# A change to a kernel

A Trainium2 kernel in Tile. Each change is traced through the code before it is run; then its result is given, and at the end why.

## The inputs

From the reference program:

~~~python
D_MODEL = 1024
BATCH = 1
SEQ = 128
DEPTH = 2
DEC_BATCH = 1
DEC_SEQ = 1024
PAST_LEN = 128
GRID_W = 64
N_MIXERS = 2
N_A = (DEPTH + 1) // 2
N_B = DEPTH // 2
HG_HEADS = 8
HG_DK = D_MODEL // HG_HEADS
HG_DV = D_MODEL // HG_HEADS
SCAN_CHUNK = 64
MIX_CHUNK = 128
ROWS_PER_CHUNK = MIX_CHUNK // GRID_W
CM_GROUPS = 8
CM_GROUP_W = D_MODEL // CM_GROUPS
D_FF = 4 * D_MODEL
N_MOD = 6
EPS = 1e-6
kernel_name = "hybrid_hgrn2_chunkmlp_diffusion_step"
_first_inputs = setup_inputs
_narrow_inputs = setup_inputs
~~~

The reference program's inputs, by name, type and shape:

~~~text
x_prompt: float32 [1, 128, 1024]
x_sample: float32 [1, 1024, 1024]
state_hgrn: float32 [1, 1, 2, 8, 128, 128]
c: float32 [1, 1024]
c_ctx: float32 [1024]
ada_w: float32 [2, 1024, 6144]
ada_b: float32 [2, 6144]
norm_mix_g: float32 [2, 1024]
norm_mlp_g: float32 [2, 1024]
mlp_w1: float32 [2, 1024, 4096]
mlp_w2: float32 [2, 4096, 1024]
hgrn_w_in: float32 [1, 1024, 5120]
hgrn_lb_logits: float32 [2, 2, 1024]
hgrn_onorm_g: float32 [1, 8, 128]
hgrn_w_out: float32 [1, 1024, 1024]
cm_w_in: float32 [1, 1024, 2048]
cm_ln_g: float32 [1, 1024]
cm_ln_b: float32 [1, 1024]
cm_w_s: float32 [1, 8, 128, 128]
cm_b_s: float32 [1, 8, 128]
cm_w_out: float32 [1, 1024, 1024]
final_norm_g: float32 [1024]
~~~

## The kernel

This version passes the check below. Parts that the changes do not touch are left out, as marked.

~~~python
from contextlib import ExitStack
import concourse.bass as bass
import concourse.tile as tile
from concourse import mybir
from concourse._compat import with_exitstack
F32 = mybir.dt.float32
F32R = mybir.dt.float32r
U8 = mybir.dt.uint8
AF = mybir.ActivationFunctionType
ALU = mybir.AluOpType
PSUM = bass.MemoryType.PSUM
EPS = 1e-6
T = 1152
NC = 9
TB = 384
NTB = 3
KD = 8
V_NORM_MIX = 0
V_NORM_MLP = 16
V_FINAL = 32
V_LN_G = 40
V_LN_B = 48
V_ONORM = 56
V_LOGIT = 64
V_COND = 96
V_ADA_B = 112
V_COLS = 208
def cut(t, off, dims):
    a = t[:]
    return bass.AP(a.tensor, a.offset + off, [list(a.ap[0])] + [list(d) for d in dims])
# ... lines 31 to 55 left out
):
    nc = tc.nc
    const = ctx.enter_context(tc.tile_pool(name="const", bufs=1))
    big = ctx.enter_context(tc.tile_pool(name="big", bufs=1))
    wpool = ctx.enter_context(tc.tile_pool(name="wpool", bufs=2))
    scr = ctx.enter_context(tc.tile_pool(name="scr", bufs=4))
    psum = ctx.enter_context(tc.tile_pool(name="psum", bufs=4, space=PSUM))
    vec_sb = const.tile([128, V_COLS], F32, name="vec_sb")
    nc.sync.dma_start(out=vec_sb, in_=vecs)
    id_sb = const.tile([128, 128], F32, name="id_sb")
    sel_sb = const.tile([128, 6], F32, name="sel_sb")
    pick = const.tile([128, 4], F32R, name="pick")
    mask_sb = const.tile([128, 5, 32], U8, name="mask_sb")
    ones_d = const.tile([128, 128], F32, name="ones_d")
    ones_h = const.tile([128, 128], F32, name="ones_h")
    eps_sb = const.tile([128, 1], F32, name="eps_sb")
    sc32 = const.tile([128, KD, 32], F32, name="sc32")
    sgc = const.tile([128, KD, 2], F32, name="sgc")
    mod = const.tile([128, 2, 48, 2], F32, name="mod")
    amod = const.tile([128, 4, KD, 2], F32, name="amod")
    lb = const.tile([128, 16], F32, name="lb")
    oml = const.tile([128, 16], F32, name="oml")
    lbm = const.tile([128, 16], F32, name="lbm")
# ... lines 79 to 86 left out
    def alloc_x():
        for k in range(KD):
            t = big.tile([128, T], F32, tag="X", name=f"x{k}", bufs=KD)
            xtiles[k] = t
    def ptile(name):
        return big.tile([128, TB], F32R, tag="P", name=name, bufs=48)
    def stile(name, n=TB):
        return scr.tile([128, n], F32, tag="s", name=name)
    def zps(name):
        return psum.tile([128, TB], F32, tag="z", name=name)
    def gps(name):
        return psum.tile([128, TB], F32, tag="g", name=name, bufs=3)
    def ranges(j):
        return [(0, 128, 0), (128, TB, 1)] if j == 0 else [(0, TB, 1)]
    def tbs(j):
        return slice(j * TB, (j + 1) * TB)
    specs = []
# ... lines 104 to 106 left out
    for part in range(2):
        for p in range(4):
            specs.append((w_out[part, p], [2, 4, 128], nc.vector if part == 0 else nc.gpsimd))
    def mlp_specs(l):
        for b in range(8):
            for n in range(4):
                specs.append((w1[l, 4 * b + n], [KD, 128], nc.gpsimd if b == 0 else nc.vector))
            for p in range(4):
                specs.append((w2[l, b, p], [2, 4, 128], nc.gpsimd if b == 7 else nc.vector))
# ... lines 116 to 124 left out
    wextra = []
    wrot = [0]
    raws = {}
    whl = {}
    wstate = {"load": 0, "split": 0, "use": 0}
    def w_load():
        i = wstate["load"]
        if i >= len(specs):
            return
        src, shape, _ = specs[i]
        raw = wpool.tile([128] + shape, F32, tag="raw", name="wraw", bufs=2)
        nc.sync.dma_start(out=raw, in_=src)
        raws[i] = raw
        wstate["load"] += 1
    def w_split():
        i = wstate["split"]
        if i >= len(specs):
            return
        if wstate["load"] <= i:
            w_load()
        _, shape, eng = specs[i]
        if wextra:
            wrot[0] = (wrot[0] + 1) % 4
            pool, sfx = (wextra[0], "x") if wrot[0] < 2 else (wpool, "")
        else:
            pool, sfx = wpool, ""
        raw = raws.pop(i)
        hi = pool.tile([128] + shape, F32R, tag="wh" + sfx, name="whi")
        lo = pool.tile([128] + shape, F32R, tag="wl" + sfx, name="wlo")
        nc.scalar.activation(hi, raw, AF.Copy)
        eng.tensor_tensor(out=lo, in0=raw, in1=hi.bitcast(F32), op=ALU.subtract)
        whl[i] = (hi, lo)
        wstate["split"] += 1
        while wstate["load"] < min(len(specs), wstate["split"] + (2 if wextra else 1)):
            w_load()
    def w_next():
        i = wstate["use"]
        wstate["use"] += 1
        while wstate["split"] <= i:
            w_split()
        return whl.pop(i)
    def w_ahead(depth=None):
        d = depth if depth is not None else (3 if wextra else 1)
        n = 0
        while wstate["split"] < wstate["use"] + d and n < 2:
            w_split()
            n += 1
    def mm3(ps, wh, wl, act, n, k0=0, k1=None):
        for k in range(k0, n if k1 is None else k1):
            ah, al = act(k)
            nc.tensor.matmul(ps, wh(k), ah, start=(k == 0), stop=False)
            nc.tensor.matmul(ps, wh(k), al, start=False, stop=False)
            nc.tensor.matmul(ps, wl(k), ah, start=False, stop=(k == n - 1))
    def mm_k(ps, w, act):
        mm3(ps, lambda k: w[0][:, k, :], lambda k: w[1][:, k, :], act, KD)
    def mm_p(ps, w, n2, act):
        mm3(ps, lambda k: w[0][:, n2, k, :], lambda k: w[1][:, n2, k, :], act, 4)
    def split(dst_h, dst_l, src, eng):
        nc.scalar.activation(dst_h, src, AF.Copy)
        eng.tensor_tensor(out=dst_l, in0=src, in1=dst_h.bitcast(F32), op=ALU.subtract)
    ada_pool = [wpool, "raw", 2]
    def ada_load(l, s, k0, per):
        pool, tag, bufs = ada_pool
        raw = pool.tile([128, per, 512], F32, tag=tag, name="adar", bufs=bufs)
        kp, k2 = divmod(k0, 2)
        nc.sync.dma_start(out=raw, in_=ada_w[s, kp, :, k2:k2 + per, :])
        return raw
    def ada_gen(slabs, depth=1, tag="n", per=2):
        todo = [(l, s, k0) for l, s in slabs for k0 in range(0, KD, per)]
        bufs = 1 if tag == "n" else 3
        ahead = [ada_load(*t, per) for t in todo[:depth]]
        ps = None
        for i, (l, s, k0) in enumerate(todo):
            yield
            if k0 == 0:
                ps = psum.tile([128, 512], F32, tag=tag, name="adaps", bufs=bufs)
            raw = ahead.pop(0)
            for k2 in range(per):
                kk = k0 + k2
                g = kk % 4
                nc.tensor.matmul(ps[32 * g:32 * g + 32, :], sc32[:, kk, :], raw[:, k2, :],
                                 start=(kk < 4), stop=(kk >= 4))
            if i + depth < len(todo):
                ahead.append(ada_load(*todo[i + depth], per))
            if k0 + per == KD:
                sbs = []
                for hf in range(2):
                    sb = stile("adas", 256)
                    nc.scalar.activation(sb, ps[:, hf * 256:(hf + 1) * 256], AF.Copy)
                    sbs.append(sb)
                yield
                pt = psum.tile([128, 4, 2], F32, tag=tag, name="adapt", bufs=bufs)
                for q in range(4):
                    nc.tensor.matmul(pt[:, q, :], sbs[q // 2][:, (q % 2) * 128:(q % 2 + 1) * 128], sel_sb[:, 0:2],
                                     start=True, stop=True)
                c0 = V_ADA_B + 48 * l + 4 * s
                nc.vector.tensor_tensor(out=mod[:, l, 4 * s:4 * s + 4, :], in0=pt,
                                        in1=vec_sb[:, c0:c0 + 4].unsqueeze(2).to_broadcast([128, 4, 2]), op=ALU.add)
    def ada_vec(l, s0, per, load, bc_tile, part):
        n = 48 - s0
        todo = [(qt, g) for qt in range(4) for g in range(n // per)]
        ahead = [load(*t) for t in todo[:2 // per or 1]]
        bc = None
        for i, (qt, g) in enumerate(todo):
            if g == 0:
                bc = bc_tile()
                for hf in range(2):
                    row = stile("row", 256)
                    nc.sync.dma_start(out=row, in_=crow[qt, hf].to_broadcast([128, 256]))
                    b = bc[:, hf * 256:(hf + 1) * 256]
                    yield
                    nc.scalar.activation(b, row, AF.Sigmoid)
                    nc.vector.tensor_tensor(out=b, in0=b, in1=row, op=ALU.mult)
            raw = ahead.pop(0)
            for p in range(per):
                if p % 2 == 0:
                    yield
                s = s0 + per * g + p
                for c in range(2):
                    acc = mod[:, l, s, c:c + 1] if qt == 0 else part[:, s - s0, c:c + 1]
                    junk = psum.tile([128, 256], F32, tag="g", name="junk", bufs=3)
                    nc.vector.scalar_tensor_tensor(out=junk, in0=raw[:, p], scalar=1.0,
                                                   in1=bc[:, c * 256:(c + 1) * 256],
                                                   op0=ALU.mult, op1=ALU.mult, accum_out=acc)
            j = i + (2 // per or 1)
            if j < len(todo):
                ahead.append(load(*todo[j]))
            if g == n // per - 1:
                c0 = V_ADA_B + 48 * l + s0
                add = part if qt else vec_sb[:, c0:c0 + n].unsqueeze(2).to_broadcast([128, n, 2])
                nc.vector.tensor_tensor(out=mod[:, l, s0:], in0=mod[:, l, s0:], in1=add, op=ALU.add)
    def ada_vec0():
        def load(qt, g):
            raw = wpool.tile([128, 4, 256], F32, tag="raw", name="adav", bufs=2)
            nc.sync.dma_start(out=raw, in_=ada_w0[qt, g])
            return raw
        def bc_tile():
            return psum.tile([128, 512], F32, tag="n", name="bc", bufs=1)
        return ada_vec(0, 16, 4, load, bc_tile, mod[:, 1, 16:, :])
    def ada_vec1(pool):
        part = pool.tile([128, 48, 2], F32, name="part")
        def load(qt, s):
            raw = pool.tile([128, 1, 256], F32, tag="ada", name="adav", bufs=2)
            nc.sync.dma_start(out=raw, in_=ada_w1[qt, s])
            return raw
        def bc_tile():
            return pool.tile([128, 512], F32, tag="bc", name="bc", bufs=1)
        return ada_vec(1, 0, 1, load, bc_tile, part)
    def make_a(i, k0=0, k1=KD):
        l, sub = divmod(i, 2)
        sc = mod[:, l, 24 * sub + 8 + k0:24 * sub + 8 + k1, :]
        g0 = (V_NORM_MIX if sub == 0 else V_NORM_MLP) + 8 * l
        g = vec_sb[:, g0 + k0:g0 + k1].unsqueeze(2).to_broadcast([128, k1 - k0, 2])
        nc.vector.scalar_tensor_tensor(out=amod[:, i, k0:k1], in0=sc, scalar=1.0, in1=g, op0=ALU.add, op1=ALU.mult)
    accs = {}
    sq_pool = [scr, "s", 4]
    def sq_step(j, k, eng=None):
        xs = xtiles[k][:, tbs(j)]
        if j not in accs:
            acc = scr.tile([128, TB], F32, tag="acc", name="acc", bufs=1)
            nc.scalar.activation(acc, xs, AF.Square)
            accs[j] = acc
        else:
            p, tag, n = sq_pool
            sq = p.tile([128, TB], F32, tag=tag, name="sq", bufs=n)
            nc.scalar.activation(sq, xs, AF.Square)
            (eng or (nc.vector if k == 7 else nc.gpsimd)).tensor_tensor(out=accs[j], in0=accs[j], in1=sq, op=ALU.add)
    rstds = {}
    def rms_fin(j, pool=None):
        ss = psum.tile([128, TB], F32, tag="n", name="ss", bufs=1)
        nc.tensor.matmul(ss, ones_d, accs.pop(j), start=True, stop=True)
        r = (pool or scr).tile([128, TB], F32, tag="rstd", name="rstd", bufs=1)
        nc.scalar.activation(r, ss, AF.Sqrt, bias=eps_sb[:, 0:1])
        nc.vector.reciprocal(r, r)
        rstds[j] = r
    H = {}
    def norm_a(i, j, k):
# ... lines 302 to 305 left out
        t = stile("nt")
        hh = ptile("hh")
        for a, b, c in ranges(j):
            sl = slice(j * TB + a, j * TB + b)
            av = amod[:, i, k, c:c + 1]
            bv = mod[:, l, 24 * sub + k, c:c + 1]
            nc.vector.scalar_tensor_tensor(out=t[:, a:b], in0=xtiles[k][:, sl], scalar=av, in1=r[:, a:b],
                                           op0=ALU.mult, op1=ALU.mult)
            nc.scalar.activation(hh[:, a:b], t[:, a:b], AF.Identity, bias=bv)
        return t, hh
    def norm_b(i, j, k, t, hh):
        l, sub = divmod(i, 2)
        hl = ptile("hl")
        for a, b, c in ranges(j):
            bv = mod[:, l, 24 * sub + k, c:c + 1]
            nc.vector.scalar_tensor_tensor(out=hl[:, a:b], in0=t[:, a:b], scalar=bv,
                                           in1=hh[:, a:b].bitcast(F32), op0=ALU.add, op1=ALU.subtract)
        H[k, j] = (hh, hl)
    def norm_gen(i, j, fin=True, k0=0, k1=KD):
        if fin:
# ... lines 326 to 328 left out
        for k in range(k0, k1):
            cur = norm_a(i, j, k)
            if last:
                norm_b(i, j, k - 1, *last)
                yield
            last = cur
        norm_b(i, j, k1 - 1, *last)
        yield
    def drain(g):
        for _ in g:
            pass
    def step(g):
        next(g, None)
    def hact(j):
        return lambda k: H[k, j]
    def resid(l, m, n, j, ps):
        for a, b, c in ranges(j):
            xs = xtiles[n][:, j * TB + a:j * TB + b]
            g = mod[:, l, 8 * m + n, c:c + 1]
            nc.vector.scalar_tensor_tensor(out=xs, in0=ps[:, a:b], scalar=g, in1=xs, op0=ALU.mult, op1=ALU.add)
    def qstep(queue):
        while queue:
            try:
                next(queue[0])
                return True
            except StopIteration:
                queue.pop(0)
        return False
    def qdrain(queue):
        while qstep(queue):
            pass
    def idle():
        return iter(())
    def first_groups(body, pend):
        ws = [w_next()]
        for j in range(NTB):
            for i in range(3):
                if j == 0 and i > 0:
                    ws.append(w_next())
                if i == 0 and j < 2:
                    while len(pend) > 2 - j:
                        qstep(pend)
                body(i, ws[i], j)
                if j == 2 and i > 0:
                    w_split()
                for _ in range(3):
                    qstep(pend)
                if j == 1 and i == 2:
                    qdrain(pend)
    def tail_groups(bodies, make_norm, per_step, lag, per_w):
        queue = []
        for j in range(NTB):
            for n, body in enumerate(bodies):
                if j and n == lag:
                    queue.append(make_norm(j - 1))
                body(j)
                for _ in range(per_step):
                    qstep(queue)
                if j == 0 and n == 0:
                    w_ahead()
                if j == NTB - 1 and n >= per_w and n % per_w == 0:
                    w_split()
        queue.append(make_norm(NTB - 1))
        return queue
    with tc.manual_schedule():
        l0 = vec_sb[:, V_LOGIT:V_LOGIT + 16]
        l1 = vec_sb[:, V_LOGIT + 16:V_LOGIT + 32]
        nc.vector.tensor_tensor(out=lbm, in0=l0, in1=l1, op=ALU.max)
        nc.vector.tensor_tensor(out=lb, in0=l0, in1=lbm, op=ALU.subtract)
        nc.vector.tensor_tensor(out=oml, in0=l1, in1=lbm, op=ALU.subtract)
        nc.scalar.activation(lb, lb, AF.Exp)
        nc.scalar.activation(oml, oml, AF.Exp)
        nc.vector.tensor_tensor(out=oml, in0=oml, in1=lb, op=ALU.add)
        nc.vector.reciprocal(lbm, oml)
        nc.vector.tensor_tensor(out=lb, in0=lb, in1=lbm, op=ALU.mult)
        nc.vector.tensor_scalar(out=oml, in0=lb, scalar1=-1.0, scalar2=1.0, op0=ALU.mult, op1=ALU.add)
        alloc_x()
        nc.sync.dma_start(out=sel_sb, in_=sel)
        nc.vector.tensor_copy(pick, sel_sb[:, 2:6])
        for k in range(KD):
            nc.sync.dma_start(out=xtiles[k][:, tbs(0)], in_=xT[k, :, tbs(0)])
        zp0 = {}
        with tc.tile_pool(name="start", bufs=14, reuse_waits="tile") as sp:
            ada_pool[:] = [sp, "ada", 14]
            def steps(g, n):
                for _ in range(n):
                    step(g)
            def loads(j):
                for k in range(KD):
                    nc.sync.dma_start(out=xtiles[k][:, tbs(j)], in_=xT[k, :, tbs(j)])
            def squares(j, eng):
                for k in range(KD):
                    sq_step(j, k, eng)
            ada = ada_gen([(0, 2), (0, 0)], depth=8, tag="g")
            step(ada)
            w_load()
            loads(1)
            ada2 = ada_gen([(0, 3), (0, 1)], depth=8, tag="g")
            step(ada2)
            w_load()
            nc.sync.dma_start(out=id_sb, in_=ident)
            loads(2)
            squares(0, nc.vector)
            rms_fin(0, sp)
            steps(ada, 10)
            make_a(0, 0, 4)
            w_split()
            w0 = w_next()
            drain(norm_gen(0, 0, False, 0, 4))
            squares(1, nc.vector)
            def z0_half(j, k0, k1):
                if j not in zp0:
                    zp0[j] = zps("zps")
                mm3(zp0[j], lambda k: w0[0][:, k, :], lambda k: w0[1][:, k, :], hact(j), KD, k0, k1)
            z0_half(0, 0, 4)
            steps(ada2, 5)
# ... lines 445 to 449 left out
            drain(ada2)
            ada_pool[:] = [wpool, "raw", 2]
            drain(norm_gen(0, 0, False, 4, 8))
            z0_half(0, 4, 8)
        for k, _ in enumerate(norm_gen(0, 1, False, 4, 8)):
            sq_step(2, 2 * k, nc.gpsimd)
            sq_step(2, 2 * k + 1, nc.gpsimd)
        def start_norms():
            for _ in range(10):
                yield
            for _ in norm_gen(0, 2):
                yield
            mk = stile("mk", 160)
            nc.sync.dma_start(out=mk, in_=masks)
            nc.vector.tensor_copy(mask_sb.rearrange("p l t -> p (l t)"), mk)
            yield
        pend0 = start_norms()
        OG = {}
        ogt = {}
        with tc.tile_pool(name="gla", bufs=1, reuse_waits="tile") as gla:
            def z_groups(h):
                st = {}
                def silu(dst):
                    def f(j, ps):
                        s = stile("sig")
                        nc.scalar.activation(s, ps, AF.Sigmoid)
                        nc.vector.tensor_tensor(out=dst[:, tbs(j)], in0=ps, in1=s, op=ALU.mult)
                    return f
                def vtok(vt):
                    def f(j, ps):
                        s = stile("vT")
                        nc.scalar.activation(s, ps, AF.Copy)
                        return lambda: vtr(vt, j, s)
                    return f
                def vtr(vt, j, s):
                    tp = gps("vtp")
                    for c in range(3):
                        nc.tensor.transpose(tp[:, c * 128:(c + 1) * 128], s[:, c * 128:(c + 1) * 128], id_sb)
                    nc.scalar.activation(vt[:, 3 * j:3 * j + 3, :], tp.rearrange("p (c v) -> p c v", v=128), AF.Copy)
                def gate(F, d):
                    def f(j, ps):
                        Fs = F[:, d, tbs(j)]
                        nc.scalar.activation(Fs, ps, AF.Sigmoid)
                        nc.gpsimd.tensor_scalar(out=Fs, in0=Fs, scalar1=oml[:, 8 * d + h:8 * d + h + 1],
                                                scalar2=lb[:, 8 * d + h:8 * d + h + 1], op0=ALU.mult, op1=ALU.add)
                    return f
                evs = {}
                def begin(sect):
                    w = w_next()
                    if sect == 4:
                        og = big.tile([128, T], F32, tag="X", name=f"og{h}", bufs=KD)
                        ogt[h] = og
                        st["og"] = og
                        ev = silu(og)
                    elif sect == 3:
                        st["v"] = gla.tile([128, NC, 128], F32, tag="vtok", name="vtok", bufs=2)
                        ev = vtok(st["v"])
                    elif sect == 0:
                        st["q"] = gla.tile([128, T], F32, tag="q", name="q")
                        ev = silu(st["q"])
                    else:
                        if sect == 1:
                            st["F"] = gla.tile([128, 2, T], F32, tag="F", name="F")
                        ev = gate(st["F"], sect - 1)
                    evs[sect] = (w, ev)
                if h == 0:
                    st["v"] = gla.tile([128, NC, 128], F32, tag="vtok", name="vtok", bufs=2)
                    evs[3] = (w0, vtok(st["v"]))
                    seq = [(3, 0), (0, 0), (3, 1), (0, 1), (3, 2), (0, 2)]
                    seq += [(sect, j) for sect in (1, 2, 4) for j in range(NTB)]
                else:
                    seq = [(sect, j) for sect in (4, 3, 0, 1, 2) for j in range(NTB)]
                post = None
                for sect, j in seq:
                    if sect not in evs:
                        begin(sect)
                    w, ev = evs[sect]
                    if h == 0 and sect == 3 and j < 2:
                        ps = zp0[j]
                        if j == 1:
                            z0_half(1, 4, 8)
                    else:
                        ps = zps("zps")
                        mm_k(ps, w, hact(j))
                    if post:
                        post()
                    post = ev(j, ps)
                    if (j == 0 and h + j + (sect in (1, 2, 4)) > 0) or (h == 0 and sect == 3 and j == 2):
                        w_ahead()
                    yield st
                if post:
                    post()
            order = [(0, 0), (1, 2), (0, 1), (1, 1), (0, 2), (1, 0)]
            def gla_gen(h, st):
                q, F, vt, og = st["q"], st["F"], st["v"], st["og"]
                K = gla.tile([128, 2, T], F32, tag="K", name="K")
                Q = gla.tile([128, 2, T], F32, tag="Q", name="Q")
                A = gla.tile([128, NC, 128], F32, tag="A", name="A")
                A32 = gla.tile([128, NC, 32], F32, tag="A32", name="A32")
                TT = gla.tile([128, T + T // 2], F32, tag="TT", name="TT")
                for j in range(NTB):
                    nc.gpsimd.tensor_scalar(out=K[:, :, tbs(j)], in0=F[:, :, tbs(j)], scalar1=-1.0, scalar2=1.0,
                                            op0=ALU.mult, op1=ALU.add)
                ks = gla.tile([128, T], F32, tag="km", name="ks", bufs=2)
                nc.vector.tensor_tensor(out=ks, in0=K[:, 0, :], in1=K[:, 1, :], op=ALU.add)
                nc.vector.tensor_tensor(out=Q[:, 0, :], in0=q, in1=F[:, 1, :], op=ALU.mult)
                nc.vector.tensor_tensor(out=Q[:, 1, :], in0=q, in1=F[:, 0, :], op=ALU.mult)
                def kmix(hh):
                    return cut(K, 0, [[2 * hh, T // (2 * hh)], [T + hh, 2], [1, hh]])
                def kview(km, hh):
                    return km.rearrange("p (b two i) -> p b two i", two=2, i=hh)
                def blocks(name, lhs, cs, m, rhs):
                    ps = psum.tile([128, len(cs), m], F32, tag="g", name=name, bufs=3)
                    for i, c in enumerate(cs):
                        for b in range(128 // m):
                            t0 = c * 128 + m * b
                            nc.tensor.matmul(ps[m * b:m * b + m, i, :], lhs[:, t0:t0 + m], rhs(c, b),
                                             start=True, stop=True)
                    return ps
                def spread(ps, cs, m):
                    for b in range(128 // m):
                        nc.scalar.activation(A[m * b:m * b + m, cs, m * (b ^ 1):m * (b ^ 1) + m],
                                             ps[m * b:m * b + m], AF.Copy)
                km = gla.tile([128, T], F32, tag="km", name="km", bufs=2)
                nc.scalar.activation(kview(km, 1), kmix(1), AF.Copy)
                yield
                yield
                ps = blocks("aps", ks, range(NC), 32, lambda c, b: q[:, c * 128 + 32 * b:c * 128 + 32 * b + 32])
                nc.scalar.activation(A32, ps, AF.Copy)
                yield
                Tcur, t0c = F, 0
                hh = 1
                for lev in range(7):
                    nb = T // (2 * hh)
                    n = T // hh
                    Tn, t0n = TT, (0 if lev % 2 == 0 else T)
                    if lev < 5:
                        pss = [blocks("lps", km, range(NC), 32, lambda c, b: cut(
                            Q, c * 128 + 32 * b, [[2 * hh, 16 // hh], [T + hh, 2], [1, hh]]))]
                    else:
                        pss = [blocks("lps", km, cs, hh, lambda c, b: Q[:, 1 - b % 2, c * 128 + hh * (b ^ 1):
                                                                        c * 128 + hh * (b ^ 1) + hh])
                               for cs in ([range(NC)] if lev == 5 else [range(5), range(5, NC)])]
                    nc.gpsimd.tensor_tensor(out=cut(Tn, t0n, [[1, n]]), in0=cut(Tcur, t0c, [[2, n]]),
                                            in1=cut(Tcur, t0c + 1, [[2, n]]), op=ALU.mult)
                    nc.vector.tensor_tensor(out=kmix(hh), in0=kview(km, hh),
                                            in1=cut(Tcur, t0c + 1, [[2, nb], [n - 1, 2], [0, hh]]), op=ALU.mult)
                    if lev < 6:
                        km = gla.tile([128, T], F32, tag="km", name="km", bufs=2)
                        nc.scalar.activation(kview(km, 2 * hh), kmix(2 * hh), AF.Copy)
                    q0 = cut(Q, 0, [[2 * hh, nb], [1, hh]])
                    q1 = cut(Q, T + hh, [[2 * hh, nb], [1, hh]])
                    nc.vector.tensor_tensor(out=q0, in0=q0, in1=cut(Tcur, t0c + n + 1, [[2, nb], [0, hh]]), op=ALU.mult)
                    nc.vector.tensor_tensor(out=q1, in0=q1, in1=cut(Tcur, t0c, [[2, nb], [0, hh]]), op=ALU.mult)
                    if lev < 5:
                        nc.vector.copy_predicated(A32, mask_sb[:, lev:lev + 1, :].to_broadcast([128, NC, 32]), pss[0])
                    elif lev == 5:
                        spread(pss[0], slice(0, NC), 32)
                        for b in range(4):
                            nc.scalar.activation(A[32 * b:32 * b + 32, :, 32 * b:32 * b + 32],
                                                 A32[32 * b:32 * b + 32], AF.Copy)
                    else:
                        spread(pss[0], slice(0, 5), 64)
                        spread(pss[1], slice(5, NC), 64)
                    Tcur, t0c = Tn, t0n
                    hh *= 2
                    yield
                S = []
                for d in range(2):
                    Sd = gla.tile([128, 8, 128], F32, tag="km", name=f"S{d}", bufs=2)
                    S.append(Sd)
                    nc.sync.dma_start(out=Sd[:, 0 if d == 0 else 7, :], in_=state[d, h])
                for part in range(2):
                    for d, j in order[3 * part:3 * part + 3]:
                        tp = gps("ktp")
                        for c in range(3):
                            t0 = (3 * j + c) * 128
                            nc.tensor.transpose(tp[:, c * 128:(c + 1) * 128], K[:, d, t0:t0 + 128], id_sb)
                        nc.scalar.activation(K[:, d, tbs(j)], tp, AF.Copy)
                    yield
                for part in range(2):
                    for d, j in order[3 * part:3 * part + 3]:
                        ups = gps("ups")
                        cs = [3 * j + c for c in range(3)]
# ... lines 634 to 650 left out
                def o_part(j):
                    ops = gps("ops")
                    for c in range(3):
# ... lines 654 to 657 left out
                        if ci > 0:
                            nc.tensor.matmul(o, S[0][:, ci - 1, :], Q[:, 1, tk], start=False, stop=False)
                            nc.tensor.matmul(o, S[1][:, ci - 1, :], Q[:, 0, tk], start=False, stop=True)
                    ogs = og[:, tbs(j)]
                    nc.scalar.activation(cut(TT, j * TB, [[1, TB]]), ops, AF.Square)
                    nc.vector.scalar_tensor_tensor(out=ogs, in0=ops, scalar=vec_sb[:, V_ONORM + h:V_ONORM + h + 1],
                                                   in1=ogs, op0=ALU.mult, op1=ALU.mult)
# ... lines 665 to 670 left out
                ss = psum.tile([128, n4], F32, tag="g", name="oss", bufs=3)
                for b in range(4):
                    nc.tensor.matmul(ss[32 * b:32 * b + 32], ones_h[:, 0:32], cut(TT, b * n4, [[1, n4]]),
                                     start=True, stop=True)
                r = stile("orstd", n4)
                nc.scalar.activation(r, ss, AF.Sqrt, bias=eps_sb[:, 0:1])
                nc.vector.reciprocal(r, r)
                rh = scr.tile([128, n4], F32R, tag="s", name="rh")
                rl = scr.tile([128, n4], F32R, tag="s", name="rl")
                split(rh, rl, r, nc.vector)
                yield
                yield
                for b in range(4):
                    rp = psum.tile([128, n4], F32, tag="g", name="orp", bufs=3)
                    lhs = pick[:, b:b + 1].to_broadcast([128, 128])
                    nc.tensor.matmul(rp, lhs, rh, start=True, stop=False)
                    nc.tensor.matmul(rp, lhs, rl, start=False, stop=True)
                    ogs = og[:, b * n4:(b + 1) * n4]
                    nc.vector.tensor_tensor(out=ogs, in0=ogs, in1=rp, op=ALU.mult)
                    if b % 2:
                        yield
            def split_og(h, j):
                oh = ptile("oh")
                ol = ptile("ol")
                split(oh, ol, ogt[h][:, tbs(j)], nc.gpsimd)
                OG[h, j] = (oh, ol)
            def out_group(part, w, np_, n2, j):
                ps = zps("wops")
                mm_p(ps, w, n2, lambda k: OG[4 * part + k, j])
                resid(0, 2, 2 * np_ + n2, j, ps)
            ada = ada_vec0()
            cur = idle()
            prev = idle()
            slot = 0
            for h in range(8):
                for st in z_groups(h):
                    step(prev)
                    step(cur)
                    if h > 0 and slot % 4 != 3:
                        step(ada)
                    if h == 0:
                        for _ in range(5):
                            step(pend0)
                    slot += 1
                drain(prev)
                prev, cur = cur, gla_gen(h, st)
                step(cur)
            drain(ada)
            make_a(1)
            for j in range(NTB):
                for h in range(4):
                    split_og(h, j)
            alloc_x()
            for k in range(4):
                nc.sync.dma_start(out=xtiles[k], in_=xT[k])
            for np_ in range(3):
                w = w_next()
                for n2 in range(2):
                    for j in range(NTB):
                        out_group(0, w, np_, n2, j)
                        if j == 0 and n2 == 0:
                            w_ahead()
                        step(prev)
                        step(cur)
                        if np_ == 1 and n2 == 0:
                            for h in range(4, 7):
                                split_og(h, j)
                            if j == 2:
                                for k in range(4, 7):
                                    nc.sync.dma_start(out=xtiles[k], in_=xT[k])
            drain(prev)
            drain(cur)
            for j in range(NTB):
                split_og(7, j)
            nc.sync.dma_start(out=xtiles[7], in_=xT[7])
        rest = ctx.enter_context(tc.tile_pool(name="rest", bufs=2, reuse_waits="tile"))
        wextra.append(rest)
        sq_pool[:] = [rest, "sq", 3]
        w = w_next()
        for n2 in range(2):
            for j in range(NTB):
                out_group(0, w, 3, n2, j)
                w_ahead()
        ws = {}
        def wo_body(np_, n2):
            def f(j):
                if np_ not in ws:
                    ws[np_] = w_next()
                out_group(1, ws[np_], np_, n2, j)
                sq_step(j, 2 * np_ + n2)
            return f
        pend = tail_groups([wo_body(p, n2) for p in range(4) for n2 in range(2)], lambda j: norm_gen(1, j), 1, 3, 2)
        def mlp(l, pend, make_norm, yp, ada):
            hid = {}
            def a_body(n, w, j):
                ps = zps("aps1")
                mm_k(ps, w, hact(j))
                rl = stile("rl")
                nc.scalar.activation(rl, ps, AF.Relu)
                sq = stile("sqh")
                nc.scalar.activation(sq, rl, AF.Square)
                hh = yp.tile([128, TB], F32R, tag="Y", name="hidh")
                hl = yp.tile([128, TB], F32R, tag="Y", name="hidl")
                split(hh, hl, sq, nc.vector)
                hid[n % 4, j] = (hh, hl)
            def b_body(w, np_, n2, j):
                ps = zps("bps")
                mm_p(ps, w, n2, lambda k: hid[k, j])
                resid(l, 5, 2 * np_ + n2, j, ps)
            step(ada)
            for blk in range(8):
                if blk == 0:
# ... lines 783 to 786 left out
                for n in todo:
                    w = w_next()
                    for j in range(NTB):
                        a_body(n, w, j)
                        if j == 0:
                            w_ahead()
                        step(ada)
                if blk < 7:
                    for np_ in range(4):
                        w = w_next()
                        for n2 in range(2):
                            for j in range(NTB):
                                b_body(w, np_, n2, j)
                                if j == 0 and n2 == 0:
                                    w_ahead()
                                step(ada)
                else:
                    ws = {}
                    def t_body(np_, n2):
                        def f(j):
                            if np_ not in ws:
                                ws[np_] = w_next()
                            b_body(ws[np_], np_, n2, j)
                            sq_step(j, 2 * np_ + n2)
                        return f
                    drain(ada)
                    if l == 0:
                        make_a(2)
                        make_a(3)
                    return tail_groups([t_body(p, n2) for p in range(4) for n2 in range(2)], make_norm, 1, 3, 2)
        with tc.tile_pool(name="y0", bufs=24, reuse_waits="tile") as yp:
            with tc.tile_pool(name="adap", bufs=1, reuse_waits="tile") as ap:
                pend = mlp(0, pend, lambda j: norm_gen(2, j), yp, ada_vec1(ap))
        def gmlp(gm, pend):
            v = gm.tile([128, NC, 1024], F32, name="v")
# ... lines 822 to 824 left out
            for half in range(2):
                ws = [w_next()]
                for c in range(NC):
                    j, o = divmod(c, 3)
                    ps = psum.tile([128, 512], F32, tag="z", name="vps")
                    for k in range(KD):
                        if len(ws) <= k // 2:
                            ws.append(w_next())
                        wh, wl = ws[k // 2]
                        ah = H[k, j][0][:, o * 128:(o + 1) * 128]
# ... lines 835 to 837 left out
                        nc.tensor.matmul(ps, al, wh[:, k % 2, :], start=False, stop=(k == KD - 1))
                        if c == NC - 1 and k % 2 == 1 and k < KD - 1:
                            w_split()
                    nc.scalar.activation(v[:, c, half * 512:(half + 1) * 512], ps, AF.Gelu_apprx_tanh)
                    if half == 0 and c < 6:
                        for _ in range(4):
                            qstep(pend)
# ... lines 845 to 847 left out
                        if c == 5:
                            qdrain(pend)
                    if half == 1 and o == 2:
                        ln(gm, v, j)
            return v
        def ln(gm, v, j):
            mv = gm.tile([128, 3, 2], F32, tag="mv", name="mv", bufs=1)
            for i in range(3):
                bs = gm.tile([128, 2, 6], F32, tag="bs", name="bs", bufs=1)
# ... lines 857 to 859 left out
            rs = gm.tile([128, 3], F32, tag="lnr", name="lnr", bufs=1)
# ... lines 861 to 867 left out
        def s_load(gm, g):
            wsg = gm.tile([128, 128], F32, tag="wsg", name="wsg", bufs=2)
            nc.sync.dma_start(out=wsg, in_=w_s[g])
            bsg = gm.tile([128, 128], F32, tag="bsg", name="bsg", bufs=2)
            nc.sync.dma_start(out=bsg, in_=b_s[g:g + 1, :].to_broadcast([128, 128]))
            sw[g] = (wsg, bsg)
        def gmlp2(gm, v):
            US = {}
            c3 = "p (c t) -> p c t"
            def spatial(g, j, u, wsg, bias):
                sp = gps("sps")
                for c in range(3):
                    nc.tensor.matmul(sp[:, c * 128:(c + 1) * 128], v[:, 3 * j + c, g * 128:(g + 1) * 128], wsg,
                                     start=True, stop=True)
                s = stile("s")
                nc.vector.scalar_tensor_tensor(out=s.rearrange(c3, t=128), in0=sp.rearrange(c3, t=128),
                                               scalar=vec_sb[:, V_LN_G + g:V_LN_G + g + 1],
                                               in1=bias.unsqueeze(1).to_broadcast([128, 3, 128]),
                                               op0=ALU.mult, op1=ALU.add)
                us = v[:, 3 * j:3 * j + 3, g * 128:(g + 1) * 128]
                nc.vector.tensor_tensor(out=us, in0=s.rearrange(c3, t=128), in1=u.rearrange(c3, t=128), op=ALU.mult)
            def us_split(g, j):
                uh = ptile("uh")
                ul = ptile("ul")
                src = v[:, 3 * j:3 * j + 3, g * 128:(g + 1) * 128]
                nc.scalar.activation(uh.rearrange(c3, t=128), src, AF.Copy)
                eng = nc.gpsimd if g % 4 == 3 else nc.vector
                eng.tensor_tensor(out=ul.rearrange(c3, t=128), in0=src, in1=uh.bitcast(F32).rearrange(c3, t=128),
                                  op=ALU.subtract)
                US[g, j] = (uh, ul)
            for g in range(8):
# ... lines 899 to 903 left out
                for j in range(NTB):
# ... lines 905 to 908 left out
                    if j == 0:
                        w_ahead()
                        rps = psum.tile([128, 128], F32, tag="g", name="rowsum", bufs=3)
# ... lines 912 to 918 left out
            def o_body(n, w, j):
                ps = zps("cops")
                mm_k(ps, w, lambda k: US[k, j])
                resid(1, 2, n, j, ps)
# ... lines 923 to 931 left out
            def t_body(i):
                def f(j):
                    if i not in ws:
                        ws[i] = w_next()
                    o_body(4 + i, ws[i], j)
                    if j > 0:
                        sq_step(j, i)
                    sq_step(j, 4 + i)
                return f
            return tail_groups([t_body(i) for i in range(4)], lambda j: norm_gen(3, j), 2, 1, 1)
        lnb = const.tile([128, KD], F32, name="lnb")
        nc.vector.tensor_scalar(out=lnb, in0=vec_sb[:, V_LN_B:V_LN_B + 8], scalar1=128.0, scalar2=None, op0=ALU.mult)
        with tc.tile_pool(name="gm", bufs=1, reuse_waits="tile") as gm:
            v = gmlp(gm, pend)
            pend = gmlp2(gm, v)
        def final_gen(j):
            rms_fin(j)
            yield
            r = rstds.pop(j)
            for k in range(KD):
                y = stile("y")
                nc.vector.scalar_tensor_tensor(out=y, in0=xtiles[k][:, tbs(j)],
                                               scalar=vec_sb[:, V_FINAL + k:V_FINAL + k + 1], in1=r,
                                               op0=ALU.mult, op1=ALU.mult)
                nc.sync.dma_start(out=yT[k, :, tbs(j)], in_=y)
                yield
        with tc.tile_pool(name="y1", bufs=24, reuse_waits="tile") as yp:
# ... lines 959 to 961 left out
    def f(a):
        return np.ascontiguousarray(a)
    def cols(a):
        return a.reshape(-1, 128).T
# ... lines 966 to 999 left out
_OUTS = [("yT", (KD, 128, T)), ("new_state", (2, 8, 128, 128))]
def kernel(**inputs):
# ... lines 1002 to 1006 left out
    args = [nc.dram_tensor(n, a.shape, mybir.dt.from_np(a.dtype), kind="ExternalInput").ap() for n, a in arrays.items()]
    for n, shape in _OUTS:
        args.append(nc.dram_tensor(n, shape, F32, kind="ExternalOutput").ap())
# ... lines 1010 to 1015 left out
~~~

## The check

Each version is built for the chip and then run in the instruction-level simulator with its race detector on. The run must end, and the outputs must be finite and agree with the reference within bounds. A version can fail by a data race, a semaphore race, a deadlock, NaN or inf, wrong values, a read of memory that it has not written, or a refusal by the build. The simulator fills memory that was never written with NaN and refuses most reads of bytes that still belong to an earlier tile. Tile gives a tile its slot at its first write; tiles of one tag take their slots in the order in which the code first writes them, while other ready work may be reordered; a deadlock over slots is found when the kernel is built.

## Change 1, to the kernel above

~~~diff
--- before.py
+++ after.py
@@ -220,7 +220,7 @@
                 c0 = V_ADA_B + 48 * l + 4 * s
                 nc.vector.tensor_tensor(out=mod[:, l, 4 * s:4 * s + 4, :], in0=pt,
                                         in1=vec_sb[:, c0:c0 + 4].unsqueeze(2).to_broadcast([128, 4, 2]), op=ALU.add)
-    def ada_vec(l, s0, per, load, bc_tile, part):
+    def ada_vec(l, s0, per, load, bc_tile, part, junk_tile):
         n = 48 - s0
         todo = [(qt, g) for qt in range(4) for g in range(n // per)]
         ahead = [load(*t) for t in todo[:2 // per or 1]]
@@ -242,8 +242,7 @@
                 s = s0 + per * g + p
                 for c in range(2):
                     acc = mod[:, l, s, c:c + 1] if qt == 0 else part[:, s - s0, c:c + 1]
-                    junk = psum.tile([128, 256], F32, tag="g", name="junk", bufs=3)
-                    nc.vector.scalar_tensor_tensor(out=junk, in0=raw[:, p], scalar=1.0,
+                    nc.vector.scalar_tensor_tensor(out=junk_tile(), in0=raw[:, p], scalar=1.0,
                                                    in1=bc[:, c * 256:(c + 1) * 256],
                                                    op0=ALU.mult, op1=ALU.mult, accum_out=acc)
             j = i + (2 // per or 1)
@@ -253,14 +252,14 @@
                 c0 = V_ADA_B + 48 * l + s0
                 add = part if qt else vec_sb[:, c0:c0 + n].unsqueeze(2).to_broadcast([128, n, 2])
                 nc.vector.tensor_tensor(out=mod[:, l, s0:], in0=mod[:, l, s0:], in1=add, op=ALU.add)
-    def ada_vec0():
+    def ada_vec0(junk_tile):
         def load(qt, g):
             raw = wpool.tile([128, 4, 256], F32, tag="raw", name="adav", bufs=2)
             nc.sync.dma_start(out=raw, in_=ada_w0[qt, g])
             return raw
         def bc_tile():
             return psum.tile([128, 512], F32, tag="n", name="bc", bufs=1)
-        return ada_vec(0, 16, 4, load, bc_tile, mod[:, 1, 16:, :])
+        return ada_vec(0, 16, 4, load, bc_tile, mod[:, 1, 16:, :], junk_tile)
     def ada_vec1(pool):
         part = pool.tile([128, 48, 2], F32, name="part")
         def load(qt, s):
@@ -269,7 +268,9 @@
             return raw
         def bc_tile():
             return pool.tile([128, 512], F32, tag="bc", name="bc", bufs=1)
-        return ada_vec(1, 0, 1, load, bc_tile, part)
+        def junk_tile():
+            return psum.tile([128, 256], F32, tag="g", name="junk", bufs=3)
+        return ada_vec(1, 0, 1, load, bc_tile, part, junk_tile)
     def make_a(i, k0=0, k1=KD):
         l, sub = divmod(i, 2)
         sc = mod[:, l, 24 * sub + 8 + k0:24 * sub + 8 + k1, :]
@@ -384,7 +385,7 @@
                 body(j)
                 for _ in range(per_step):
                     qstep(queue)
-                if j == 0 and n == 0:
+                if j == 0 and n < 2:
                     w_ahead()
                 if j == NTB - 1 and n >= per_w and n % per_w == 0:
                     w_split()
@@ -546,6 +547,7 @@
                 Q = gla.tile([128, 2, T], F32, tag="Q", name="Q")
                 A = gla.tile([128, NC, 128], F32, tag="A", name="A")
                 A32 = gla.tile([128, NC, 32], F32, tag="A32", name="A32")
+                spare[:] = [cut(A, 0, [[1, 256]]), cut(A32, 0, [[1, 256]])]
                 TT = gla.tile([128, T + T // 2], F32, tag="TT", name="TT")
                 for j in range(NTB):
                     nc.gpsimd.tensor_scalar(out=K[:, :, tbs(j)], in0=F[:, :, tbs(j)], scalar1=-1.0, scalar2=1.0,
@@ -692,13 +694,14 @@
             def split_og(h, j):
                 oh = ptile("oh")
                 ol = ptile("ol")
-                split(oh, ol, ogt[h][:, tbs(j)], nc.gpsimd)
+                split(oh, ol, ogt[h][:, tbs(j)], nc.vector if h % 2 else nc.gpsimd)
                 OG[h, j] = (oh, ol)
             def out_group(part, w, np_, n2, j):
                 ps = zps("wops")
                 mm_p(ps, w, n2, lambda k: OG[4 * part + k, j])
                 resid(0, 2, 2 * np_ + n2, j, ps)
-            ada = ada_vec0()
+            spare = []
+            ada = ada_vec0(lambda: spare[0] if slot % 15 < 7 else spare[1])
             cur = idle()
             prev = idle()
             slot = 0
@@ -706,24 +709,26 @@
                 for st in z_groups(h):
                     step(prev)
                     step(cur)
-                    if h > 0 and slot % 4 != 3:
+                    if h > 0 and slot % 15 in (2, 3, 4, 5, 6, 9, 10, 11, 12, 13, 14):
                         step(ada)
                     if h == 0:
                         for _ in range(5):
                             step(pend0)
+                    if h == 7 and slot % 15 > 12:
+                        for hh in range(4):
+                            split_og(hh, slot % 15 - 13)
                     slot += 1
                 drain(prev)
                 prev, cur = cur, gla_gen(h, st)
                 step(cur)
             drain(ada)
             make_a(1)
-            for j in range(NTB):
-                for h in range(4):
-                    split_og(h, j)
+            for h in range(4):
+                split_og(h, 2)
             alloc_x()
             for k in range(4):
                 nc.sync.dma_start(out=xtiles[k], in_=xT[k])
-            for np_ in range(3):
+            for np_ in range(4):
                 w = w_next()
                 for n2 in range(2):
                     for j in range(NTB):
@@ -731,7 +736,8 @@
                         if j == 0 and n2 == 0:
                             w_ahead()
                         step(prev)
-                        step(cur)
+                        if j < 2 or n2 == 0:
+                            step(cur)
                         if np_ == 1 and n2 == 0:
                             for h in range(4, 7):
                                 split_og(h, j)
@@ -746,11 +752,6 @@
         rest = ctx.enter_context(tc.tile_pool(name="rest", bufs=2, reuse_waits="tile"))
         wextra.append(rest)
         sq_pool[:] = [rest, "sq", 3]
-        w = w_next()
-        for n2 in range(2):
-            for j in range(NTB):
-                out_group(0, w, 3, n2, j)
-                w_ahead()
         ws = {}
         def wo_body(np_, n2):
             def f(j):
~~~

### Trace

1. The diff, hunk by hunk.
 - `ada_vec` gains `junk_tile`; the discarded output no longer always comes from PSUM tag "g".
 - `ada_vec0` passes `junk_tile` through; `ada_vec1` keeps the PSUM "g" tile.
 - `tail_groups`: `w_ahead()` at j=0 for n=0 and n=1.
 - `gla_gen`: `spare[:]` holds 256-column views of A and A32 (gla pool, one slot each).
 - `split_og`: odd heads subtract on VectorE.
 - `spare = []`, and a lambda choosing A for `slot % 15 < 7`, else A32.
 - Head loop: ada steps at slots 2–6 and 9–14; head 7 splits og 0–3 at slots 13 and 14 (tag "P", 48 slots).
 - After the loop only j=2 of heads 0–3 is split.
 - `for np_ in range(4)`; `step(cur)` skipped at n2=1, j=2.
 - The later block computing part 0, np_=3 is removed.

2. Operand legality of the new junk. A is [128, 9, 128], 1152 columns; A32 is [128, 9, 32], 288 columns; 256 fit both. The instruction reads `raw` (SBUF) and `bc` (PSUM in `ada_vec0`) and writes SBUF, so there is one PSUM input, within the limit the Trainium skill gives for a VectorE instruction. `spare` is a closure name, set by the first step of `gla_gen(0)` before ada's first step at h=1. Closed.

3. Does junk overwrite live data? `z_groups` yields 15 times for every head. `gla_gen(h)` is stepped once after its own group (first yield), so slot 0 reaches the second yield, slot 1 writes A32, slots 2–6 run levels 0–4, slot 7 level 5, slot 8 level 6. A(h) is first used for results at slot 7, where `spread` and the diagonal copies write it, and slot 8 fills the 64-wide blocks; together all 128 columns of every row. Junk in A at slots 2–6 is therefore overwritten. A32 is last read at slot 7 by the copy into A's diagonal, and junk enters it at slots 9–14. The values are safe.

4. Could junk's early first write of A(h) wait on A(h-1)? With one slot, A(h-1)'s readers must all precede slot 2 of the next group. Those readers are in lines of `gla_gen` and `o_part` that are left out. The earlier head stands after its sixteenth yield at slot 14, and slots 0, 1 and 2 each step `prev` before ada. The exact point cannot be fixed from the printed lines.

5. Does ada finish before `drain(ada)`, where slot is 120 and the lambda would choose A(7)? There are 32 items, two yields each, plus two for each of four `qt`: 72 yields, 73 steps. Heads 1–7 give 11 steps each, 77. It ends at head 7, slot 10, so the drain issues nothing.

6. P slots for early splits. The 48 slots hold H (8 × 3 × 2). At head 7, sections run 4, 3, 0, 1, 2, so slot 12 is (2, 0), slot 13 is (2, 1), slot 14 is (2, 2). At slot 13 the splits with j=0 need 8 slots; the 16 tiles of H[k, 0] had their last matmul at slot 12. At slot 14 another 8, and H[k, 1] had its last matmul at slot 13. Heads 0–3 are drained by then, so their og values are final. These waits point backwards.

7. Weights: the loop over `np_` now takes all four part-0 weights with `w_next()` in the same specs order, so the sequence is kept. The extra `w_ahead()` makes at most two splits per call and stops at `use + 3`. No fault is visible there.

8. The moved np_=3 group. `out_group(0, w, 3, n2, j)` calls `resid(0, 2, 2 * np_ + n2, ...)`, so n2=0 addresses `xtiles[6]` and n2=1 addresses `xtiles[7]`. Who writes them first after the second `alloc_x()`? x0–x3 are loaded just before the loop. x4–x6 are loaded at np_=1, n2=0, j=2 by `for k in range(4, 7)`. First trip np_=0 uses x0 and x1; np_=2 uses x4 and x5; np_=3, n2=0 uses x6: all loaded. x7 is loaded by `nc.sync.dma_start(out=xtiles[7], in_=xT[7])`, which still stands after the loop, after `drain(cur)` and after `split_og(7, j)`. The removed block ran after that load; the moved one runs before it.

9. What does the machine meet at np_=3, n2=1, j=0? The instruction is `scalar_tensor_tensor(out=xs, in0=ps..., in1=xs)` on VectorE, with `xs` in x7. It is x7's first write, so x7 must take an X slot here. Tag X has `bufs=KD`, 8 slots: og0–og6 have given theirs to x0–x6, all of which are read later, and og7 holds the eighth. og7 is released only after all its accessors.

10. Are og7's accessors all earlier? No: `for j in range(NTB): split_og(7, j)` comes after the loop and reads `ogt[7]`. With h=7 odd, the changed line puts `tensor_tensor(out=dst_l, in0=src, ...)` on VectorE, behind the `resid` instruction. The Trainium skill states that the VectorE queue is strict FIFO. So `resid` waits for og7's release, and that release waits for a subtraction queued behind `resid`. Neither can start.

11. Could the slot wait be avoided by reordering? `manual_schedule` fixes the issue order as far as the printed lines show, and a hoisted split would first need head 7's remaining output steps. Even if a slot were granted, `in1=xs` would read unloaded bytes and the later DMA of `xT[7]` would erase the sum, so no ordering rescues the code.

12. Weighing: step 4 is only open, while steps 8–10 are certain on every trip to np_=3, n2=1. The slot must be obtained before the unwritten read can execute, so the cycle comes ahead of the uninitialised read and of the lost residual. The forecast is a deadlock over the X slot of og7, found at build, with the unwritten read of x7 as the lesser alternative.

Verdict before the run: it deadlocks (chance of passing: 3 in 100).

### Result

The version deadlocked.

~~~text
DeadlockException: Deadlock detected!
Tile x7_8023 (needed by I-8900, InstTensorScalarPtr from kernel.py::349) is waiting for a slot of tag 'X' of pool 'big' (bufs=8); all of that tag's slots are held by og7_6983, x0_8016, x1_8017, x2_8018, x3_8019, x4_8020, x5_8021, x6_8022.
If the tiles on a line above must be live at the same time, raise bufs= for their tag or give some of them another tag.
  line 1011, in kernel: with tile.TileContext(nc) as tc:
~~~

## Trying a fix

Steps 8 to 10 found it: `x7_8023`, needed by I-8900, the `resid` at line 349, waits behind `og7_6983`, whose splits follow the loop. Head 7, its splits and x7's load must precede `np_ == 3, n2 == 1`. Weight slots of `tail_groups` need mending too.

~~~diff
--- before.py
+++ after.py
@@ -386,5 +386,5 @@
                 for _ in range(per_step):
                     qstep(queue)
-                if j == 0 and n < 2:
+                if j == 0 and n < per_w:
                     w_ahead()
                 if j == NTB - 1 and n >= per_w and n % per_w == 0:
@@ -732,4 +732,10 @@
                 w = w_next()
                 for n2 in range(2):
+                    if np_ == 3 and n2 == 1:
+                        drain(prev)
+                        drain(cur)
+                        for j in range(NTB):
+                            split_og(7, j)
+                        nc.sync.dma_start(out=xtiles[7], in_=xT[7])
                     for j in range(NTB):
                         out_group(0, w, np_, n2, j)
@@ -745,11 +751,7 @@
                                 for k in range(4, 7):
                                     nc.sync.dma_start(out=xtiles[k], in_=xT[k])
-            drain(prev)
-            drain(cur)
-            for j in range(NTB):
-                split_og(7, j)
-            nc.sync.dma_start(out=xtiles[7], in_=xT[7])
         rest = ctx.enter_context(tc.tile_pool(name="rest", bufs=2, reuse_waits="tile"))
         wextra.append(rest)
+        wrot[0] = 3
         sq_pool[:] = [rest, "sq", 3]
         ws = {}
~~~

og7 is released before x7's first write. Two hidden slot cycles are closed: part 1's first weight now sits in `wpool`, so `wrot[0] = 3` sends the next two to `rest` and the fourth to `wpool`; `n < per_w` keeps `gmlp2` from splitting a fifth weight while four are live. P holds exactly 48 OG tiles. The main risk is A's early junk write, whose earlier readers stand on left-out lines; it is likely safe. Chance of passing: 82 in 100.

The patched version passed the check.

The run confirms that the three edits together pass; none was tested alone, and the patched version was not run on a chip. The patch cures the fault: og7 is read and x7 loaded before the update. It gives up overlap, since head 7's remaining steps, its splits and x7's load now all precede np_=3, n2=1. The rest of the change stays, but the second `w_ahead()` goes from `gmlp2`, where per_w is 1.

## Why change 1 failed

Tile's slot rule decides the case: a tile takes its slot at its first write, and with every slot of the tag held, that write waits for a holder's last access. In the passing kernel the removed block ran np_=3 only after head 7's split and the load of x7.

The weights fall under the same rule. Each pool has two slots for `wh` and two for `wl`, and `tail_groups` keeps all four part-1 weights live through j=0, 1 and 2. Before the change, the removed block's `w_ahead()` calls split the first of them with `wextra` set, which dealt the four two and two. `n == 0` likewise kept `gmlp2` at four. The build stopped before these places, so no program exists for the failing version.

The trace in hindsight. The forecast was right, and steps 8 to 10 decided it. The message names exactly the holders given in step 9.

Step 7 was wrong to see no fault in the weights, though the build stopped before reaching one. The first part-1 weight is now split into `wpool` before `wextra.append(rest)`, so with `wrot[0]` at 0 three of the four that `wo_body` keeps live fall to the two slots of `wpool`. With per_w=1, `w_ahead()` at n=1 also splits a fifth weight while four are live. The patched version changes both places. The recount agrees with steps 5 and 6: 72 yields, 77 ada steps with the last needed at head 7, slot 10, and 48 P slots.

Step 4 rested on left-out lines; the patched version keeps the junk writes into A and passes, so no deadlock or race came of them in that run. Step 11 rested partly on a guess about ordering, which the message does not settle. The unwritten read of x7 named in steps 11 and 12 was not run.

To carry over. When a loop bound is raised to absorb a later block, work out which tiles the extra trips read or write. Check that each tile's load still comes before its use, and that no last access of the tile holding its slot waits, by data or by queue order, on the new tile's first write. Then recount which pool each prefetched weight falls to, since the removed block may have set that rotation.
